# A change to a kernel

A Trainium2 kernel in raw Bass for eight cores. Each change is traced through the code before it is run; then its result is given, and at the end why.

## The inputs

From the reference program:

~~~python
D_MODEL = 1024
BATCH = 1
SEQ = 512
DEPTH = 1
BRANCH_WIDTH = D_MODEL // 2
A_DK = 64
A_DV = 2 * A_DK
A_HEADS = BRANCH_WIDTH // A_DV
A_QK = A_HEADS * 2 * A_DK
B_DK = 64
B_DV = 64
B_HEADS = BRANCH_WIDTH // B_DV
B_GROUPS = 2
B_HPG = B_HEADS // B_GROUPS
CMP_LEN = 32
CMP_STRIDE = 16
SLC_LEN = 64
SLC_TOPK = 16
WIN = 512
PHI_HIDDEN = 256
N_NSA_BRANCH = 3
C_WIDTH = BRANCH_WIDTH
C_WINDOWS = (2, 4, 8, 16)
C_GROUPS = len(C_WINDOWS)
C_GDIM = C_WIDTH // C_GROUPS
N_BRANCH = 3
Q_BLOCK = 128
EPS = 1e-6
NEG_INF = -1e30
BIG = 1e30
SPLIT_SIZES = (A_QK, A_QK, BRANCH_WIDTH, BRANCH_WIDTH,
               B_HEADS * B_DK, N_NSA_BRANCH * 2 * B_GROUPS * B_DK,
               B_HEADS * N_NSA_BRANCH, BRANCH_WIDTH,
               C_WIDTH, C_WIDTH,
               N_BRANCH * D_MODEL)
N_IN = sum(SPLIT_SIZES)
kernel_name = 'hybrid_diff_nsa_pool_block'
_drawn_inputs = setup_inputs
def setup_inputs(seed: int = 0) -> dict:
    key = jax.random.key(seed)
    ks = jax.random.split(key, 20)
    L, D = DEPTH, D_MODEL
    nrm = lambda k, shape, s: jax.random.normal(k, shape, jnp.float32) * s
    return {
        'x': nrm(ks[0], (BATCH, SEQ, D), 1.0),
        'norm_g': 1.0 + nrm(ks[1], (L, D), 0.1),
        'w_in': nrm(ks[2], (L, D, N_IN), D ** -0.5),
        'a_q_g': 1.0 + nrm(ks[3], (L, A_DK), 0.1),
        'a_k_g': 1.0 + nrm(ks[4], (L, A_DK), 0.1),
        'a_lam': nrm(ks[5], (L, 4, A_DK), 0.1),
        'a_subln_g': 1.0 + nrm(ks[6], (L, A_DV), 0.1),
        'b_q_g': 1.0 + nrm(ks[7], (L, B_DK), 0.1),
        'b_k_g': 1.0 + nrm(ks[8], (L, N_NSA_BRANCH, B_DK), 0.1),
        'b_cmp_pos': nrm(ks[9], (L, 2, CMP_LEN, B_DK), 0.1),
        'b_phi_w1': nrm(ks[10], (L, 2, CMP_LEN * B_DK, PHI_HIDDEN), (CMP_LEN * B_DK) ** -0.5),
        'b_phi_w2': nrm(ks[11], (L, 2, PHI_HIDDEN, B_DK), PHI_HIDDEN ** -0.5),
        'c_w': nrm(ks[12], (L, C_GROUPS, C_GDIM, C_GDIM), C_GDIM ** -0.5),
        'c_scale': 1.0 + nrm(ks[13], (L, C_WIDTH), 0.1),
        'w_branch': nrm(ks[14], (L, N_BRANCH, BRANCH_WIDTH, D), BRANCH_WIDTH ** -0.5),
        'w_out': nrm(ks[15], (L, D, D), D ** -0.5),
    }
def setup_inputs(seed=0):
    import zlib
    import numpy as np
    out = dict(_drawn_inputs(seed))
    spreads = {}
    factors = {'a_lam': 17.954, 'b_q_g': 8.0, 'b_k_g': 8.0, 'b_cmp_pos': 6.185, 'a_k_g': 2.889}
    for name, (base, spread) in spreads.items():
        noise = np.random.default_rng([zlib.crc32(name.encode()), seed]).standard_normal(out[name].shape)
        drawn = base * np.exp(spread * noise) if base else spread * noise
        out[name] = __import__('jax').numpy.asarray(drawn.astype(out[name].dtype))
    for name, factor in factors.items():
        out[name] = (out[name] * factor).astype(out[name].dtype)
    return out
~~~

## The kernel

This version passes the check below. Parts that the changes do not touch are left out, as marked.

~~~python
import math
from contextlib import ExitStack
import numpy as np
import concourse.bass as bass
from concourse import mybir
F32, F32R, BF16 = mybir.dt.float32, mybir.dt.float32r, mybir.dt.bfloat16
ALU, ACT, AX = mybir.AluOpType, mybir.ActivationFunctionType, mybir.AxisListType
P = 128
NCORES = 8
EPS, NEG = 1e-6, -1e30
G, HALO = 2, 16
CMP_STRIDE = 16
LAM_INIT = 0.8 - 0.6 * math.exp(-0.3 * 0)
def hybrid_trunk(nc, xT, xoT, xo, gT, qpos, inv_cnt, rows_in, posT, cscaleT, w_in, b_phi_w1, b_phi_w2, c_w,
                 w_branch, w_out, out):
    D, SEQ = xT.shape
    NT, NK = SEQ // P, D // P
    Q = xo.shape[0]
    QH = Q + HALO
    BW = w_branch.shape[1]
    NF = BW // P
    DK = 64
    AH, BH = BW // (2 * DK), BW // DK
    HPG = BH // G
    CP = SEQ // CMP_STRIDE
    NCMP = CP - 1
    CMP_LEN = 2 * CMP_STRIDE
    LP = CMP_LEN // 2
    HID = b_phi_w1.shape[3]
    NH = HID // P
    NG = 3 * BH
    HK = NK // 2
    HALF = HK * BW
    T2_X = 2 * G * SEQ + LP * 2 * G * CP
    N2 = D // BW
    C_AQ, C_AK, C_AV, C_AG, C_BQ = (i * BW for i in range(5))
    C_CMP = 5 * BW
    C_SW = C_CMP + 4 * DK
    C_BBG = C_CMP + 12 * DK
    C_BG = C_BBG + NG
    C_CU, C_CG, C_MG = C_BG + BW, C_BG + 2 * BW, C_BG + 3 * BW
# ... lines 42 to 46 left out
    SCHEDULE = """
# ... lines 48 to 73 left out
    def parse(text):
        return tuple(int(w) if w.isdigit() else w for w in text.split())
    steps = [parse(t) for t in SCHEDULE.split(",")]
    steps = [s if len(s) > 1 else s + (0,) for s in steps]
    CHUNK_COL = {"aq": C_AQ, "ak": C_AK, "av": C_AV, "bq": C_BQ, "ag": C_AG, "bg": C_BG, "cg": C_CG, "sw": C_SW}
    CHUNK_COL.update({f"mg{b}{n}": C_MG + b * D + n * BW for b in range(3) for n in range(N2)})
    def item(name):
        c, _, h = name.partition(".")
# ... lines 82 to 101 left out
    KV_ITEMS = ["sw.0", "sw.1", "av.0", "av.1", "ak.0", "ak.1", "cmp"]
# ... lines 103 to 107 left out
    NKV, NOWN, NX = 2, 7, 4
    def use_step(i, last):
        if i[0] not in KV_ITEMS:
            return steps.index(("own", i[0]))
        if i[0] == "cmp":
            return steps.index(("cmp", last))
        return steps.index(("kv", i[0].split(".")[0], (NT - 1) * last))
    in_order = [s[1] for s in steps if s[0] in ("split", "load")]
    items = [item(n) for n in in_order]
    NAMES = [i[0] for i in items]
    RING = {r: [n for n, i in enumerate(items) if i[4] == r] for r in ("kv", "own")}
# ... lines 119 to 125 left out
    def chunk_of(name):
        return name.split(".")[0]
    chunks = []
# ... lines 129 to 132 left out
    R_CHUNKS = [c for c in chunks if c in CHUNK_COL or c == "bbg"]
# ... lines 134 to 139 left out
    TR_KINDS = ("sums", "ktr", "qtr", "pt", "gtr", "otr", "htr", "phi2", "kctr", "cpt", "mtr")
# ... lines 141 to 144 left out
        elif s[0] in TR_KINDS:
            tr_jobs.append(s)
    def tiles(kind, *names):
        return [(kind, c, t) for c in names for t in range(NT)]
    UNIT_ORDER = list(range(AH, AH + 2 * HPG)) + list(range(AH))
# ... lines 150 to 170 left out
    with ctx:
        def sem(name):
            return ctx.enter_context(nc.semaphore(name))
        def sb(name, shape, dt, c=ctx):
            return c.enter_context(nc.sbuf_tensor(name, shape, dt))
# ... lines 176 to 182 left out
        WT = sb("WT", [P, NT, Q], F32)
        zq, zg = sb("zq", [P, BW], F32), sb("zg", [P, BW], F32)
        kn, sqk = sb("kn", [P, BW], F32), sb("sqk", [P, BW], F32)
        rall = sb("rall", [P, SEQ], F32)
        S = [sb("S0", [P, BW], F32)] + [vB[:, :, :, :].rearrange("p t b n -> p (t b n)")[:, b * BW:(b + 1) * BW] for b in range(2)]
# ... lines 188 to 194 left out
        zb = sb("zb", [Q, NG], F32)
# ... lines 196 to 203 left out
        PT = sb("PT", [P, 2, NT, HPG, P], F32, early)
# ... lines 205 to 212 left out
        acc = sb("acc", [P, BW], F32, late_a)
# ... lines 214 to 226 left out
        X = sb("X", [P, LP, 2, G * CP], F32, early)
# ... lines 228 to 231 left out
        Y = sb("Y", [P, BW], F32, late_h)
        PTc = sb("PTc", [P, HPG, P], F32, late_h)
        xr = sb("xr", [P, BW], F32, late_h)
# ... lines 235 to 238 left out
        PS = ctx.enter_context(nc.psum_tensor("PS", [P, 8, 512], F32))
        B_KV, B_OWN, B_SC, B_TR, B_PVB = 0, 2, 4, 5, 7
        B_PVA = B_KV + kv_tiles.index(("cmp", 0)) % 2
        NROWS = rows_in.shape[0]
# ... lines 243 to 246 left out
        T2f = T2[:, :, :, :].rearrange("p c g s -> p (c g s)")
        zh = T2f[0:G * CP, 0:2 * HID].rearrange("p (c n) -> p c n", c=2)
        HTk = T2f[:, 2 * HID:2 * HID + NH * G * CP].rearrange("p (n r) -> p n r", n=NH)
        o_ = 2 * HID + NH * G * CP
        HTv = T2f[:, o_:o_ + NH * G * P].rearrange("p (n g r b) -> p n g r b", n=NH, g=G, r=HPG)
        o_ += NH * G * P
        Vrep = T2f[:, o_:o_ + P]
        w2 = T2f[:, o_ + 2 * P:o_ + 2 * P + 2 * NH * DK].rearrange("p (c n d) -> p c n d", c=2, n=NH)
        kcn = T2f[0:G * CP, o_ + P:o_ + P + 2 * DK].rearrange("p (a d) -> p a d", a=2)
        rt, ro, rh, r2d = st[:, 0:NT], st[:, NT:NT + 1], st[0:HALO, 66:67], st[:, 67:67 + NT]
        ssk, rk = st[:, 8:24].rearrange("p (a h) -> p a h", a=2), st[:, 24:40].rearrange("p (a h) -> p a h", a=2)
        negmax, rowsum, scl = st[:, 40:42], st[:, 42:44], st[:, 44:46]
# ... lines 259 to 261 left out
        kss, krs = st[:, 64:65], st[:, 65:66]
        raw_in = [sem(f"raw_in{i}") for i in range(NKV)]
        own_in = [sem(f"own_in{i}") for i in range(NOWN)]
        x_in = [sem(f"x_in{i}") for i in range(NX)]
        gcol_in, consts_in, xo_in, inv_in, w2_in, xr_in, stored = (sem(n) for n in (
            "gcol_in", "consts_in", "xo_in", "inv_in", "w2_in", "xr_in", "stored"))
        hi_first, hi_done, lo_pool, lo_dve = sem("hi_first"), sem("hi_done"), sem("lo_pool"), sem("lo_dve")
        used_kv, used_own = sem("used_kv"), sem("used_own")
        pool_consts, dve_consts = sem("pool_consts"), sem("dve_consts")
        hT_hi_done, hT_lo_done, sqx_done, ssum_done = (sem(n) for n in ("hT_hi_done", "hT_lo_done", "sqx_done", "ssum_done"))
        sqo_done, sso_done, mean_done, r_done, rrow_done, ho_done = (sem(n) for n in (
            "sqo_done", "sso_done", "mean_done", "r_done", "rrow_done", "ho_done"))
        diag_done = sem("diag_done")
        kv_made, kn_done, va_done, t2_done = sem("kv_made"), sem("kn_done"), sem("va_done"), sem("t2_done")
        sq_done, ss_done, rk_done = sem("sq_done"), sem("ss_done"), sem("rk_done")
        tr_made, tr_hi, tr_free = sem("tr_made"), sem("tr_hi"), [sem("tr_free0"), sem("tr_free1")]
        own_summed, own_drained, tanh_done, q_normed = sem("own_summed"), sem("own_drained"), sem("tanh_done"), sem("q_normed")
        lam_s, lam_e, gate_t = sem("lam_s"), sem("lam_e"), sem("gate_t")
        scores, maxed, exped, scaled = sem("scores"), sem("maxed"), sem("exped"), sem("scaled")
        top_out, wt_half = sem("top_out"), sem("wt_half")
        wt_done, pv_made, oa_done, ob_done = sem("wt_done"), sem("pv_made"), sem("oa_done"), sem("ob_done")
        o_done, pooled = sem("o_done"), sem("pooled")
        x_pad, x_made = sem("x_pad"), [sem("x_made_dve"), sem("x_made_pool")]
        t2_half, slcwin_made = sem("t2_half"), sem("slcwin_made")
        kc_ss, kc_rs, kc_done = sem("kc_ss"), sem("kc_rs"), sem("kc_done")
        ptc_zero, merged, out_done = sem("ptc_zero"), sem("merged"), sem("out_done")
        dve_link, act_link, pool_link = sem("dve_link"), sem("act_link"), sem("pool_link")
        def slot_of(n):
            ring = items[n][4]
            i = RING[ring].index(n)
            return i, i % (NKV if ring == "kv" else NOWN), (used_kv if ring == "kv" else used_own)
        def view_of(buf, n):
            kt, nc_ = items[n][2:4]
            return buf[:, slot_of(n)[1], 0:kt * nc_].rearrange("p (k n) -> p k n", k=kt)
        def dve_share(size):
            return size // 2
        def wait_used(eng, name):
            i, _, used = slot_of(NAMES.index(name))
            eng.wait_ge(used, i + 1)
        def wait_kv_all_used(eng):
            eng.wait_ge(used_kv, len(KV_ITEMS))
        def wait_loaded(eng, n):
            i, slot, _ = slot_of(n)
            ring, slots = (raw_in, NKV) if items[n][4] == "kv" else (own_in, NOWN)
            eng.wait_ge(ring[slot], 16 * (i // slots + 1))
        HI_DVE = [n for n in RING["kv"] if NAMES[n] in ("sw.0", "sw.1")]
        def wait_hi(eng, n):
            if n in HI_DVE:
                eng.wait_ge(hi_first, HI_DVE.index(n) + 1)
            else:
                eng.wait_ge(hi_done, [m for m in RING["kv"] if m not in HI_DVE].index(n) + 1)
        def wait_split(eng, n):
            eng.wait_ge(lo_pool, slot_of(n)[0] + 1)
            eng.wait_ge(lo_dve, slot_of(n)[0] + 1)
        def last_item(chunk):
            return [n for n in NAMES if chunk_of(n) == chunk][-1]
        def wait_chunk(eng, chunk):
            wait_used(eng, last_item(chunk))
        def own_bank(chunk):
            return PS[:, B_OWN + chunks.index(chunk) % 2, :]
        def own_halves(chunk, ncols):
            b = own_bank(chunk)
            return b[0:Q, 0:ncols], b[Q:2 * Q, 0:ncols]
        def kv_bank(tile):
            return PS[:, B_KV + kv_tiles.index(tile) % 2, :]
        def wait_kv_made(eng, tile):
            eng.wait_ge(kv_made, kv_tiles.index(tile) + 1)
        def wait_kv_drained(eng, n):
            tile = kv_tiles[n]
            if tile in k_tiles:
                eng.wait_ge(kn_done, k_tiles.index(tile) + 1)
            elif tile in v_tiles:
                eng.wait_ge(va_done, v_tiles.index(tile) + 1)
            else:
                eng.wait_ge(t2_done, tile[1] + 1)
        def tr_bank(job):
            return PS[:, B_TR + tr_jobs.index(job) % 2, :]
        def wait_tr_made(eng, job):
            eng.wait_ge(tr_made, tr_jobs.index(job) + 1)
        def free_tr(ins, job):
            ins.then_inc(tr_free[tr_jobs.index(job) % 2], 1)
        def wait_tr_free(eng, job):
            j = tr_jobs.index(job)
            if j >= 2:
                eng.wait_ge(tr_free[j % 2], j // 2)
        def wait_tr_drained(eng, job):
            j = tr_jobs.index(job)
            eng.wait_ge(tr_free[j % 2], j // 2 + 1)
        TRANSPOSED = {"ktd": "ktr", "qtd": "qtr"}
        def hi_jobs(job):
            return [(TRANSPOSED.get(s[0], s[0]),) + s[1:] for s in steps if s[0] in ("ktd", "qtd", "kctr")].index(job)
        def linker(eng, s):
            n = [0]
            def link(ins):
                n[0] += 1
                ins.then_inc(s, 1)
                eng.wait_ge(s, n[0])
            return link
        def sq_no(job):
            return sq_jobs.index(job)
        LAST_A = sc_jobs.index(("sc", AH - 1)) + 1
        GATED = [c for c in chunks if c in ("ag", "bg", "cg", "phi0", "phi1")]
        NORMED = [s[1] for s in steps if s[0] == "qn" or (s[0] == "gate" and s[1] in GATED)]
        DRAINED = [s[1] for s in steps if s[0] == ("gate" if s[1] in GATED else "drain") and s[1] in chunks]
        MGS = [c for c in chunks if c[:2] == "mg"]
        TANHED = [s[1] for s in steps if s[0] == "gate" and (s[1] in GATED or s[1] in MGS)]
        SUMMED = [c for c in chunks if c in ("aq", "bq", "bbg", "ag", "bg", "cg", "phi0", "phi1") or c in MGS]
        def z_of(chunk):
            return {"aq": zq[0:Q, :], "bq": zq[Q:2 * Q, :], "ag": zg[0:Q, :], "bg": zq[0:Q, :], "cg": zg[Q:2 * Q, :]}[chunk]
        def group_pairs(v):
            return v.rearrange("p (a g d) -> p g a d", g=G, d=DK)
        def cu_views(chunk):
            c = int(chunk[2])
            return U4[:, 2 * c:2 * c + 2, :], own_bank(chunk)[:, 0:2 * QH].rearrange("p (g n) -> p g n", g=2)
        def chunk_sum(chunk):
            if chunk in MGS:
                b, n = int(chunk[2]), int(chunk[3])
                t, b_ = own_halves(chunk, BW)
                return S[b][n * Q:(n + 1) * Q, :], t, b_
            if chunk[:2] == "wb":
                t, b_ = own_halves(chunk, BW)
                n = int(chunk[3])
                return (acc, Y, kn)[int(chunk[2])][n * Q:(n + 1) * Q, :], t, b_
            if chunk == "bbg":
                t, b_ = own_halves(chunk, NG)
                return zb[:, :], t, b_
            if chunk[:3] == "phi":
                t, b_ = own_halves(chunk, HID)
                return zh[:, int(chunk[3]), :], t, b_
            t, b_ = own_halves(chunk, BW)
            if chunk in ("bq", "bg"):
                split = [v.rearrange("p (g a d) -> p g a d", g=G, d=DK) for v in (t, b_)]
                return group_pairs(z_of(chunk)), split[0], split[1]
            return z_of(chunk), t, b_
        block = ctx.enter_context(nc.Block())
        @block.sync
        def _(sp):
            def load(n):
                name, view, kt, ncol, ring = items[n]
                i, slot, _ = slot_of(n)
                if ring == "kv":
                    if i >= NKV:
                        wait_split(sp, RING["kv"][i - NKV])
                    sp.dma_start(view_of(raw, n), view).then_inc(raw_in[slot], 16)
                else:
                    if i >= NOWN:
                        sp.wait_ge(used_own, i - NOWN + 1)
                    sp.dma_start(view_of(own, n), view).then_inc(own_in[slot], 16)
            for i in range(NX):
                m = slice(i * NK // NX, (i + 1) * NK // NX)
                sp.dma_start(xall[:, m, :], xT_k[:, m, :]).then_inc(x_in[i], 16)
                if i % 2 == 1:
                    load(i // 2)
            for n in range(2, len(items)):
                if NAMES[n] == "wo0.1":
                    wait_used(sp, "phi1.1")
                    for h in range(N2):
                        sp.dma_start(xr[h * Q:(h + 1) * Q, :], xo[:, h * BW:(h + 1) * BW]).then_inc(xr_in, 16)
                load(n)
            for n in range(N2):
                sp.wait_ge(out_done, n + 1)
                sp.dma_start(out[:, n * BW:(n + 1) * BW], acc[n * Q:(n + 1) * Q, :]).then_inc(stored, 16)
            sp.wait_ge(stored, 16 * N2)
        NCONST = 16 * 4
        def bc(v, shape):
            while len(v.shape) < len(shape):
                v = v.unsqueeze(len(v.shape))
            return v.broadcast_to(shape)
        def blocks_of(eng, c):
            for g in range(G):
                b = T2[:, c, g, :]
                src = bass.AP(b.tensor, b.offset, [list(b.ap[0]), [2, LP], [CMP_STRIDE, NCMP]])
                ins = eng.tensor_tensor(X[:, :, c, g * CP:g * CP + NCMP], src,
                                        bc(pos[:, c * LP:(c + 1) * LP], [P, LP, NCMP]), ALU.add)
            return ins
        @block.gpsimd
        def _(pool):
# ... lines 439 to 450 left out
            pool.sem_inc(pool_consts, 1)
            def power(dst, src, scale, add, p0=0):
                link(pool.tensor_scalar(dst, src, scale, add, ALU.mult, ALU.add))
                return pool.tensor_tensor(dst, dst, half_pow[p0:p0 + dst.shape[0], :].broadcast_to(list(dst.shape)), ALU.pow)
# ... lines 455 to 504 left out
        def _(act):
            link = linker(act, act_link)
            act.dma_start(gcol[:, :], gT).then_inc(gcol_in, 16)
            for step in steps:
                kind, a = step[0], step[1]
                if kind == "x":
                    act.wait_ge(gcol_in, 16)
                    for k in range(a * HK, (a + 1) * HK):
                        if k % (NK // NX) == 0:
                            act.wait_ge(x_in[k * NX // NK], 16)
                        act.activation(hT_hi[:, k, :], xall[:, k, :], ACT.Copy, scale=gcol[:, k:k + 1]).then_inc(hT_hi_done, 1)
                    if a == 0:
                        act.dma_start(xoh[:, :, :], xoT.rearrange("(k p) t -> p k t", p=P)).then_inc(xo_in, 16)
# ... lines 518 to 527 left out
                elif kind == "split" and a not in HI_DVE:
# ... lines 529 to 531 left out
                    if i >= NKV:
                        act.wait_ge(used_kv, i - NKV + 1)
                    act.activation(kv_hi[:, slot, 0:size], raw[:, slot, 0:size], ACT.Copy).then_inc(hi_done, 1)
                elif kind == "sums":
                    act.wait_ge(lam_s, 1)
                    act.activation(lam2, lam2, ACT.Exp).then_inc(lam_e, 1)
                elif kind == "rrow":
                    for i, dst in enumerate((rall[:, :], r_row[:, :])):
                        wait_tr_made(act, ("rrow", i))
                        link(act.activation(dst, tr_bank(("rrow", i))[:, 0:dst.shape[1]], ACT.Copy))
                        act.sem_inc(tr_free[tr_jobs.index(("rrow", i)) % 2], 1)
                    act.sem_inc(rrow_done, 1)
                elif kind == "kd":
                    tile = (a, step[2])
                    wait_kv_made(act, tile)
                    bank = kv_bank(tile)
                    r = rt[:, step[2]:step[2] + 1]
                    if a != "ak":
                        act.wait_ge(r_done, 1)
                    if a == "av":
                        act.activation(vA[:, step[2], :], bank, ACT.Copy, scale=r).then_inc(va_done, 1)
                        continue
                    parts = bank.rearrange("p (b v n) -> p b v n", b=2, v=2)
                    if a == "sw":
                        act.activation(vB[:, step[2], :, :], parts[:, :, 1, :], ACT.Copy, scale=r)
                    j = sq_no(tile)
                    if j >= 1:
                        act.wait_ge(ss_done, j)
                    if a == "ak":
                        act.activation(sqk[:, :], bank, ACT.Square).then_inc(sq_done, 1)
                    else:
                        act.activation(sqk[:, 0:2 * P].rearrange("p (b n) -> p b n", b=2), parts[:, :, 0, :],
                                       ACT.Square).then_inc(sq_done, 1)
                elif kind == "ktd":
                    step = ("ktr",) + step[1:]
                    wait_tr_made(act, step)
                    ks, nb = (KA_hi, AH) if a == "ak" else (KB_hi, 2)
                    t = step[2]
                    if a == "ak":
                        act.wait_ge(slcwin_made, 1)
                    act.activation(ks[:, :, t * P:(t + 1) * P], tr_bank(step)[:, 0:nb * P].rearrange("p (b s) -> p b s", b=nb),
                                   ACT.Copy).then_inc(tr_hi, 1)
                elif kind == "drain":
                    if a[:2] not in ("wo", "cu", "cw"):
                        wait_chunk(act, a)
                        if a == "bg":
                            wait_tr_drained(act, ("qtr", "aq"))
                        dst, top, _ = chunk_sum(a)
                        if a in MGS and a[2] != "0":
                            act.wait_ge(slcwin_made, 1)
                        if a in R_CHUNKS:
                            act.wait_ge(r_done, 1)
                            act.activation(dst, top, ACT.Copy, scale=ro[0:Q, :]).then_inc(top_out, 1)
                        else:
                            act.activation(dst, top, ACT.Copy).then_inc(top_out, 1)
                elif kind == "qs":
                    act.wait_ge(own_summed, SUMMED.index(a) + 1)
                    j = sq_no(step)
                    if j >= 1:
                        act.wait_ge(ss_done, j)
                    p0 = 0 if a == "aq" else Q
                    act.activation(sqk[p0:p0 + Q, :], z_of(a), ACT.Square).then_inc(sq_done, 1)
                elif kind == "gate":
                    if a in GATED:
                        act.wait_ge(own_summed, SUMMED.index(a) + 1)
                        z = chunk_sum(a)[0] if a[:3] == "phi" else z_of(a)
                        act.activation(own_bank(a)[0:Q, 0:z.shape[1]], z, ACT.Tanh, scale=0.5).then_inc(tanh_done, 1)
                    elif a in MGS:
                        act.wait_ge(own_summed, SUMMED.index(a) + 1)
                        z = chunk_sum(a)[0]
                        act.activation(z, z, ACT.Tanh, scale=0.5).then_inc(tanh_done, 1)
                    elif a == "bbg":
                        act.wait_ge(own_summed, SUMMED.index(a) + 1)
                        n = HPG * 3
                        for g in range(G):
                            ins = act.activation(G3[g * Q:(g + 1) * Q, :, :].rearrange("p a j -> p (a j)"),
                                                 zb[:, g * n:(g + 1) * n], ACT.Tanh, scale=0.5)
                        ins.then_inc(gate_t, 1)
                elif kind == "qtd":
# ... lines 611 to 613 left out
                    src = tr_bank(step)[:, 0:4 * Q].rearrange("p (u q) -> p u q", u=4)
                    act.activation(Q_hi[0:Q, u0:u0 + 4, 0:Q], src[0:Q], ACT.Copy)
                    act.activation(Q_hi[Q:2 * Q, u0:u0 + 4, Q:2 * Q], src[Q:2 * Q], ACT.Copy).then_inc(tr_hi, 1)
                elif kind == "mx":
                    act.wait_ge(maxed, sc_jobs.index(("sc", a)) + 1)
# ... lines 619 to 626 left out
                elif kind == "ptd" and units[a][0] == "A":
# ... lines 628 to 631 left out
                    act.activation(WT[:, :, :], tr_bank(step).rearrange("p (k m q) -> p k m q", k=NT, m=2)[:, :, 0, :],
                                   ACT.Copy).then_inc(wt_half, 1)
                elif kind == "ptd":
                    step = ("pt", a)
# ... lines 636 to 666 left out
                elif kind == "cmpd":
                    act.wait_ge(t2_half, a + 1)
                    act.activation(T2[DK:P, a, :, 0:SEQ - 1], T2[0:DK, a, :, 1:SEQ], ACT.Copy).then_inc(t2_done, 1)
                elif kind == "xb":
                    if a == 1:
# ... lines 672 to 700 left out
        def _(dve):
            link = linker(dve, dve_link)
            def low(dst, src, hi):
                return dve.tensor_tensor(dst, src, hi.bitcast(F32), ALU.subtract)
            for step in steps:
# ... lines 706 to 751 left out
                elif kind == "sums":
# ... lines 753 to 758 left out
                    dve.wait_ge(lam_e, 1)
                    link(dve.tensor_scalar(fac[Q:2 * Q, :], lam2[Q:2 * Q, 1:2], lam2[Q:2 * Q, 0:1], -LAM_INIT, ALU.subtract, ALU.add))
                elif kind == "rdiag":
                    dve.wait_ge(r_done, 1)
                    dve.tensor_tensor(diag, ident[:, :].unsqueeze(1).broadcast_to([P, NT, P]), bc(rt, [P, NT, P]), ALU.mult)
                    dve.tensor_scalar(diag_own[0:Q, HALO:QH], ident[0:Q, 0:Q], ro[0:Q, :], None, ALU.mult)
                    link(dve.tensor_scalar(diag_own[0:HALO, 0:HALO], ident[0:HALO, 0:HALO], rh, None, ALU.mult))
                    dve.sem_inc(diag_done, 1)
                elif kind == "ks":
# ... lines 768 to 772 left out
                    dve.reduce_sum(ssk[:, j % 2, 0:nh], sqk[:, 0:nh * DK].rearrange("p (h d) -> p h d", d=DK), AX.X).then_inc(ss_done, 1)
                elif kind == "kn":
                    tile = (a, step[2])
                    j, m = sq_no(tile), k_tiles.index(tile)
                    dve.wait_ge(rk_done, j + 1)
                    if m >= 1:
                        wait_tr_made(dve, ("ktr",) + k_tiles[m - 1])
                    bank = kv_bank(tile)
                    if a == "ak":
                        dve.tensor_tensor(kn[:, :].rearrange("p (h d) -> p h d", d=DK), bank.rearrange("p (h d) -> p h d", d=DK),
                                          bc(rk[:, j % 2, :], [P, BH, DK]), ALU.mult).then_inc(kn_done, 1)
                    else:
                        v = kn[:, 0:2 * P].rearrange("p (b g d) -> p b g d", b=2, d=DK)
                        src = bank.rearrange("p (b v g d) -> p b v g d", b=2, v=2, d=DK)
                        for b in range(2):
                            ins = dve.tensor_tensor(v[:, b], src[:, b, 0], bc(rk[:, j % 2, b * G:(b + 1) * G], [P, G, DK]), ALU.mult)
                        link(ins)
                        dve.tensor_tensor(v, v, kgain[:, 1:3, :].unsqueeze(2).broadcast_to([P, 2, G, DK]), ALU.mult).then_inc(kn_done, 1)
                elif kind == "ktd":
                    step = ("ktr",) + step[1:]
                    dve.wait_ge(tr_hi, hi_jobs(step) + 1)
                    hi, lo, nb = (KA_hi, KA_lo, AH) if a == "ak" else (KB_hi, KB_lo, 2)
                    sl = slice(step[2] * P, (step[2] + 1) * P)
                    free_tr(low(lo[:, :, sl], tr_bank(step)[:, 0:nb * P].rearrange("p (b s) -> p b s", b=nb), hi[:, :, sl]), step)
                elif kind == "drain":
                    if a[:2] not in ("wo", "cu", "cw"):
                        dve.wait_ge(top_out, [c for c in chunks if c[:2] not in ("wo", "cu", "cw")].index(a) + 1)
                        dst, _, bot = chunk_sum(a)
                    if a in SUMMED:
                        if a in R_CHUNKS:
                            for d, b in ([(dst[:, g], bot[:, g]) for g in range(G)] if a in ("bq", "bg") else [(dst, bot)]):
                                ins = dve.scalar_tensor_tensor(d, b, ro[Q:2 * Q, :], d, ALU.mult, ALU.add)
                            ins.then_inc(own_summed, 1)
                        else:
                            dve.tensor_tensor(dst, bot, dst, ALU.add).then_inc(own_summed, 1)
                        dve.wait_ge(own_summed, SUMMED.index(a) + 1)
                        if a not in GATED:
                            dve.sem_inc(own_drained, 1)
                    elif a[:2] == "cu":
                        u, src = cu_views(a)
                        wait_chunk(dve, a)
                        dve.wait_ge(scores, LAST_A)
                        dve.wait_ge(rrow_done, 1)
                        link(dve.tensor_tensor(u, src, r_row[:, :].unsqueeze(1).broadcast_to([P, 2, QH]), ALU.mult))
                        dve.sem_inc(own_drained, 1)
                    elif a == "cw":
                        wait_chunk(dve, a)
                        wait_tr_drained(dve, ("gtr", "cg"))
                        src = own_bank(a)[:, 0:NF * Q].rearrange("p (g t) -> p g t", g=NF)
                        link(dve.tensor_tensor(oCf[:, :, :], src, gCT[:, :, :], ALU.mult))
                        dve.sem_inc(own_drained, 1)
                        dve.sem_inc(o_done, 1)
                    elif a[:2] == "wb":
                        link(dve.tensor_tensor(dst, bot, dst, ALU.add))
                        dve.sem_inc(own_drained, 1)
                    else:
                        n = int(a[2])
                        rows_ = slice(n * Q, (n + 1) * Q)
                        wait_chunk(dve, a)
                        top, bot = own_halves(a, BW)
                        dve.wait_ge(xr_in, 16 * N2)
                        link(dve.tensor_tensor(acc[rows_, :], top, xr[rows_, :], ALU.add))
                        dve.tensor_tensor(acc[rows_, :], bot, acc[rows_, :], ALU.add).then_inc(out_done, 1)
                elif kind == "qs":
                    j = sq_no(step)
                    p0 = 0 if a == "aq" else Q
                    dve.wait_ge(sq_done, j + 1)
                    dve.wait_ge(rk_done, j - 1)
                    dve.reduce_sum(ssk[p0:p0 + Q, j % 2, :], sqk[p0:p0 + Q, :].rearrange("p (h d) -> p h d", d=DK),
                                   AX.X).then_inc(ss_done, 1)
                elif kind == "gate":
                    if a in GATED:
                        z = chunk_sum(a)[0] if a[:3] == "phi" else z_of(a)
                        dve.wait_ge(tanh_done, TANHED.index(a) + 1)
                        link(dve.scalar_tensor_tensor(z, own_bank(a)[0:Q, 0:z.shape[1]], 1.0, z, ALU.add, ALU.mult))
                        dve.sem_inc(own_drained, 1)
                        dve.sem_inc(q_normed, 1)
                elif kind == "qn":
                    j = sq_no(("qs", a))
                    p0 = 0 if a == "aq" else Q
                    z = z_of(a).rearrange("p (h d) -> p h d", d=DK)
                    dve.wait_ge(rk_done, j + 1)
                    link(dve.tensor_tensor(z, z, bc(rk[p0:p0 + Q, j % 2, :], [Q, BH, DK]), ALU.mult))
                    if a == "aq":
                        link(dve.tensor_tensor(z, z, again[0:Q, :].unsqueeze(1).broadcast_to([Q, BH, DK]), ALU.mult))
                    dve.sem_inc(q_normed, 1)
                elif kind == "qtd":
                    step = ("qtr",) + step[1:]
# ... lines 861 to 865 left out
                elif kind == "gates":
                    v = G3[:, :, :].rearrange("p a j -> p (a j)")
                    dve.wait_ge(gate_t, 1)
                    link(dve.tensor_scalar(v, v, 1.0, 0.5, ALU.add, ALU.mult))
                    link(dve.tensor_tensor(G3[:, :, 0], G3[:, :, 0], hascmp.broadcast_to([P, HPG]), ALU.mult))
                elif kind == "mx":
# ... lines 872 to 882 left out
                elif kind == "ptd" and units[a][0] == "A":
                    step = ("pt", a)
                    dve.wait_ge(wt_half, a + 1)
                    src = tr_bank(step).rearrange("p (k m q) -> p k m q", k=NT, m=2)
                    link(dve.tensor_tensor(WT[:, :, :], WT[:, :, :], src[:, :, 1, :], ALU.add))
# ... lines 888 to 953 left out
                elif kind == "ob":
                    dve.wait_ge(pv_made, AH + 1)
                    wait_tr_drained(dve, ("gtr", "bg"))
                    o = PS[:, B_PVB, :].rearrange("p (a g q) -> p a g q", a=HPG, g=G)
                    for g in range(G):
# ... lines 959 to 962 left out
                elif kind in ("merge", "merge1"):
# ... lines 964 to 966 left out
                    for n in ns:
                        dve.wait_ge(tanh_done, TANHED.index(f"mg{b}{n}") + 1)
                    link(dve.scalar_tensor_tensor(y, S[b][rows_, :], 1.0, y, ALU.add, ALU.mult))
                    if b:
# ... lines 971 to 973 left out
        def _(pe):
            pe.wait_ge(pool_consts, 1)
            def stationary(name, k):
                c = chunk_of(name)
                half = int(name.split(".")[1]) if "." in name else 0
                if c[:3] == "phi":
                    return X[:, half * LP // 2 + k, int(c[3]), :]
                if c[:2] == "wb":
                    return oT[int(c[2])][:, k, :]
                if c[:2] == "wo":
                    return mT[:, half * HK + k, :]
                return ho[:, half * HK + k, HALO:QH]
            def own_piece(name):
                n, c = NAMES.index(name), chunk_of(name)
                w = view_of(own, n)
                kt, ncol = items[n][2:4]
                first, last = name in (c, f"{c}.0"), name == last_item(c)
                bank = own_bank(c)
                wait_loaded(pe, n)
                if first:
                    if chunks.index(c) >= 2:
                        pe.wait_ge(own_drained, DRAINED.index(chunks[chunks.index(c) - 2]) + 1)
                    if c[:2] == "wb":
                        if c[2] == "0":
                            wait_tr_drained(pe, ("otr", 0))
# ... lines 999 to 1002 left out
                    elif c[:3] == "phi":
                        pe.wait_ge(x_pad, 1)
                        pe.wait_ge(x_made[int(c[3])], 1)
                    elif c == "cw":
                        pe.wait_ge(pooled, 1)
                    elif c[:2] != "wo":
                        pe.wait_ge(ho_done, 1)
                if c[:2] == "wo":
                    wait_tr_drained(pe, ("mtr", int(name.split(".")[1])))
                if c[:2] == "cu":
                    for g in range(2):
                        for k in range(kt):
                            ins = pe.matmul(bank[:, g * QH:(g + 1) * QH], w[:, k, g * P:(g + 1) * P], ho[:, k, :],
                                            start=k == 0, stop=k == kt - 1)
                elif c == "cw":
                    for g in range(NF):
                        ins = pe.matmul(bank[:, g * Q:(g + 1) * Q], w[:, g, :], L2[:, g, 0:Q], start=True, stop=True)
                else:
                    for k in range(kt):
                        o = bank[0:Q, 0:ncol] if k % 2 == 0 else bank[Q:2 * Q, 0:ncol]
                        ins = pe.matmul(o, stationary(name, k), w[:, k, :], start=first and k < 2, stop=last and k >= kt - 2)
                ins.then_inc(used_own, 1)
            def three(o, s, m, start, stop):
                pe.matmul(o, s[0], m[0], start=start, stop=False)
                pe.matmul(o, s[0], m[1], start=False, stop=False)
                return pe.matmul(o, s[1], m[0], start=False, stop=stop)
            def transposes(step, views, idn):
                wait_tr_free(pe, step)
                n = views[0].shape[0]
                for i, v in enumerate(views):
                    ins = pe.transpose(tr_bank(step)[0:v.shape[1], i * n:(i + 1) * n], v, idn)
                ins.then_inc(tr_made, 1)
            def blocks(z, n):
                return [z[:, i * P:(i + 1) * P] for i in range(n)]
            def value_a(h):
                pe.wait_ge(wt_done, h + 1)
                pe.wait_ge(va_done, NT)
                pe.wait_ge(t2_half, 1)
                for kt in range(NT):
                    ins = pe.matmul(PS[0:Q, B_PVA, h * P:(h + 1) * P], WT[:, kt, :], vA[:, kt, h * P:(h + 1) * P],
                                    start=kt == 0, stop=kt == NT - 1)
                ins.then_inc(pv_made, 1)
            id0, id1 = ident[0:Q, 0:Q], ident[Q:2 * Q, Q:2 * Q]
            for step in steps:
# ... lines 1047 to 1049 left out
                elif kind == "sums":
                    bank = tr_bank(step)
                    pe.wait_ge(sso_done, 1)
                    pe.matmul(bank[:, 2 * NT:2 * NT + 2], sso[:, 0:2 * Q], ones[:, 0:2], start=True, stop=True)
                    pe.matmul(bank[0:HALO, 2 * NT + 2:2 * NT + 4], sso[:, 2 * Q:2 * Q + HALO], ones[:, 0:2], start=True, stop=True)
                    pe.wait_ge(ssum_done, 1)
                    for t in range(NT):
                        ins = pe.matmul(bank[:, 2 * t:2 * t + 2], rall[:, t * P:(t + 1) * P], ones[:, 0:2], start=True, stop=True)
                    ins.then_inc(tr_made, 1)
                elif kind == "rrow":
# ... lines 1060 to 1102 left out
                elif kind == "qtr":
                    pe.wait_ge(q_normed, NORMED.index(a) + 1)
                    transposes(step, blocks(z_of(a), 4), id0 if a == "aq" else id1)
                elif kind == "gtr":
                    pe.wait_ge(q_normed, NORMED.index(a) + 1)
                    transposes(step, blocks(z_of(a), 4), id0 if a == "bg" else id1)
                elif kind == "sc":
# ... lines 1110 to 1113 left out
                    wait_tr_drained(pe, ("ktr", "ak" if u == "A" else "sw", NT - 1))
                    wait_tr_drained(pe, ("qtr", "aq" if u == "A" else "bq"))
                    pe.wait_ge(dve_consts, 1)
                    k = [v[:, uk if u == "A" else uk - AH, :] for v in ((KA_hi, KA_lo) if u == "A" else (KB_hi, KB_lo))]
# ... lines 1118 to 1150 left out
                elif kind == "htr":
                    pe.wait_ge(q_normed, NORMED.index("phi1") + 1)
                    transposes(step, [zh[:, c, n * P:(n + 1) * P] for c in range(2) for n in range(NH)], ident[0:G * CP, 0:G * CP])
                elif kind == "phi2":
# ... lines 1155 to 1171 left out
def rows_of(a_q_g, a_k_g, b_q_g, b_k_g, a_subln_g, a_lam):
    return np.ascontiguousarray(np.concatenate([v.reshape(-1) for v in (a_q_g, a_k_g, b_q_g, b_k_g, a_subln_g, a_lam)]))
def kernel(x, norm_g, w_in, a_q_g, a_k_g, a_lam, a_subln_g, b_q_g, b_k_g, b_cmp_pos, b_phi_w1, b_phi_w2, c_w, c_scale,
           w_branch, w_out):
    from concourse.bass_utils import run_bass_kernel_spmd
    S, D = x.shape[1:]
# ... lines 1178 to 1204 left out
    args = [nc.dram_tensor(n, list(maps[0][n].shape), F32, kind="ExternalInput").ap() for n in names]
    args.append(nc.dram_tensor("out", [q, D], F32, kind="ExternalOutput").ap())
# ... lines 1207 to 1210 left out
~~~

## The check

Each version is built for the chip and then run in the instruction-level simulator with its race detector on. The run must end, and the outputs must be finite and agree with the reference within bounds. A version can fail by a data race, a semaphore race, a deadlock, NaN or inf, wrong values, a read of memory that it has not written, or a refusal by the build. The simulator fills memory that was never written with NaN and refuses most reads of bytes that still belong to an earlier tile.

## Change 1, to the kernel above

~~~diff
--- before.py
+++ after.py
@@ -275,10 +275,10 @@
         kv_made, kn_done, va_done, t2_done = sem("kv_made"), sem("kn_done"), sem("va_done"), sem("t2_done")
         sq_done, ss_done, rk_done = sem("sq_done"), sem("ss_done"), sem("rk_done")
         tr_made, tr_hi, tr_free = sem("tr_made"), sem("tr_hi"), [sem("tr_free0"), sem("tr_free1")]
-        own_summed, own_drained, tanh_done, q_normed = sem("own_summed"), sem("own_drained"), sem("tanh_done"), sem("q_normed")
+        wb_out, own_summed, own_drained, tanh_done, q_normed = sem("wb_out"), sem("own_summed"), sem("own_drained"), sem("tanh_done"), sem("q_normed")
         lam_s, lam_e, gate_t = sem("lam_s"), sem("lam_e"), sem("gate_t")
         scores, maxed, exped, scaled = sem("scores"), sem("maxed"), sem("exped"), sem("scaled")
-        top_out, wt_half = sem("top_out"), sem("wt_half")
+        wt_half = sem("wt_half")
         wt_done, pv_made, oa_done, ob_done = sem("wt_done"), sem("pv_made"), sem("oa_done"), sem("ob_done")
         o_done, pooled = sem("o_done"), sem("pooled")
         x_pad, x_made = sem("x_pad"), [sem("x_made_dve"), sem("x_made_pool")]
@@ -319,9 +319,8 @@
             wait_used(eng, last_item(chunk))
         def own_bank(chunk):
             return PS[:, B_OWN + chunks.index(chunk) % 2, :]
-        def own_halves(chunk, ncols):
-            b = own_bank(chunk)
-            return b[0:Q, 0:ncols], b[Q:2 * Q, 0:ncols]
+        def own_top(chunk, ncols):
+            return own_bank(chunk)[0:Q, 0:ncols]
         def kv_bank(tile):
             return PS[:, B_KV + kv_tiles.index(tile) % 2, :]
         def wait_kv_made(eng, tile):
@@ -376,23 +375,22 @@
         def chunk_sum(chunk):
             if chunk in MGS:
                 b, n = int(chunk[2]), int(chunk[3])
-                t, b_ = own_halves(chunk, BW)
-                return S[b][n * Q:(n + 1) * Q, :], t, b_
+                t = own_top(chunk, BW)
+                return S[b][n * Q:(n + 1) * Q, :], t
             if chunk[:2] == "wb":
-                t, b_ = own_halves(chunk, BW)
+                t = own_top(chunk, BW)
                 n = int(chunk[3])
-                return (acc, Y, kn)[int(chunk[2])][n * Q:(n + 1) * Q, :], t, b_
+                return (acc, Y, kn)[int(chunk[2])][n * Q:(n + 1) * Q, :], t
             if chunk == "bbg":
-                t, b_ = own_halves(chunk, NG)
-                return zb[:, :], t, b_
+                t = own_top(chunk, NG)
+                return zb[:, :], t
             if chunk[:3] == "phi":
-                t, b_ = own_halves(chunk, HID)
-                return zh[:, int(chunk[3]), :], t, b_
-            t, b_ = own_halves(chunk, BW)
+                t = own_top(chunk, HID)
+                return zh[:, int(chunk[3]), :], t
+            t = own_top(chunk, BW)
             if chunk in ("bq", "bg"):
-                split = [v.rearrange("p (g a d) -> p g a d", g=G, d=DK) for v in (t, b_)]
-                return group_pairs(z_of(chunk)), split[0], split[1]
-            return z_of(chunk), t, b_
+                return group_pairs(z_of(chunk)), t.rearrange("p (g a d) -> p g a d", g=G, d=DK)
+            return z_of(chunk), t
         block = ctx.enter_context(nc.Block())
         @block.sync
         def _(sp):
@@ -576,14 +574,23 @@
                         wait_chunk(act, a)
                         if a == "bg":
                             wait_tr_drained(act, ("qtr", "aq"))
-                        dst, top, _ = chunk_sum(a)
+                        dst, top = chunk_sum(a)
                         if a in MGS and a[2] != "0":
                             act.wait_ge(slcwin_made, 1)
                         if a in R_CHUNKS:
                             act.wait_ge(r_done, 1)
-                            act.activation(dst, top, ACT.Copy, scale=ro[0:Q, :]).then_inc(top_out, 1)
+                            for d, t_ in ([(dst[:, g], top[:, g]) for g in range(G)] if a in ("bq", "bg") else [(dst, top)]):
+                                ins = act.activation(d, t_, ACT.Copy, scale=ro[0:Q, :])
                         else:
-                            act.activation(dst, top, ACT.Copy).then_inc(top_out, 1)
+                            ins = act.activation(dst, top, ACT.Copy)
+                        if a in SUMMED:
+                            ins.then_inc(own_summed, 1)
+                            act.wait_ge(own_summed, SUMMED.index(a) + 1)
+                        else:
+                            link(ins)
+                            act.sem_inc(wb_out, 1)
+                        if a not in GATED:
+                            act.sem_inc(own_drained, 1)
                 elif kind == "qs":
                     act.wait_ge(own_summed, SUMMED.index(a) + 1)
                     j = sq_no(step)
@@ -795,19 +802,8 @@
                     sl = slice(step[2] * P, (step[2] + 1) * P)
                     free_tr(low(lo[:, :, sl], tr_bank(step)[:, 0:nb * P].rearrange("p (b s) -> p b s", b=nb), hi[:, :, sl]), step)
                 elif kind == "drain":
-                    if a[:2] not in ("wo", "cu", "cw"):
-                        dve.wait_ge(top_out, [c for c in chunks if c[:2] not in ("wo", "cu", "cw")].index(a) + 1)
-                        dst, _, bot = chunk_sum(a)
                     if a in SUMMED:
-                        if a in R_CHUNKS:
-                            for d, b in ([(dst[:, g], bot[:, g]) for g in range(G)] if a in ("bq", "bg") else [(dst, bot)]):
-                                ins = dve.scalar_tensor_tensor(d, b, ro[Q:2 * Q, :], d, ALU.mult, ALU.add)
-                            ins.then_inc(own_summed, 1)
-                        else:
-                            dve.tensor_tensor(dst, bot, dst, ALU.add).then_inc(own_summed, 1)
-                        dve.wait_ge(own_summed, SUMMED.index(a) + 1)
-                        if a not in GATED:
-                            dve.sem_inc(own_drained, 1)
+                        pass
                     elif a[:2] == "cu":
                         u, src = cu_views(a)
                         wait_chunk(dve, a)
@@ -823,16 +819,13 @@
                         dve.sem_inc(own_drained, 1)
                         dve.sem_inc(o_done, 1)
                     elif a[:2] == "wb":
-                        link(dve.tensor_tensor(dst, bot, dst, ALU.add))
-                        dve.sem_inc(own_drained, 1)
+                        dve.wait_ge(wb_out, [c for c in chunks if c[:2] == "wb"].index(a) + 1)
                     else:
                         n = int(a[2])
                         rows_ = slice(n * Q, (n + 1) * Q)
                         wait_chunk(dve, a)
-                        top, bot = own_halves(a, BW)
                         dve.wait_ge(xr_in, 16 * N2)
-                        link(dve.tensor_tensor(acc[rows_, :], top, xr[rows_, :], ALU.add))
-                        dve.tensor_tensor(acc[rows_, :], bot, acc[rows_, :], ALU.add).then_inc(out_done, 1)
+                        dve.tensor_tensor(acc[rows_, :], own_bank(a)[0:Q, 0:BW], xr[rows_, :], ALU.add).then_inc(out_done, 1)
                 elif kind == "qs":
                     j = sq_no(step)
                     p0 = 0 if a == "aq" else Q
@@ -1019,8 +1012,7 @@
                         ins = pe.matmul(bank[:, g * Q:(g + 1) * Q], w[:, g, :], L2[:, g, 0:Q], start=True, stop=True)
                 else:
                     for k in range(kt):
-                        o = bank[0:Q, 0:ncol] if k % 2 == 0 else bank[Q:2 * Q, 0:ncol]
-                        ins = pe.matmul(o, stationary(name, k), w[:, k, :], start=first and k < 2, stop=last and k >= kt - 2)
+                        ins = pe.matmul(bank[0:Q, 0:ncol], stationary(name, k), w[:, k, :], start=first and k == 0, stop=last and k == kt - 1)
                 ins.then_inc(used_own, 1)
             def three(o, s, m, start, stop):
                 pe.matmul(o, s[0], m[0], start=start, stop=False)
~~~

### Trace

**Step 1. The hunks in order.**
- Semaphores: `wb_out` is new and `top_out` is gone.
- `own_halves` becomes `own_top`, partitions 0:Q of bank 2 or 3.
- `chunk_sum` returns two values instead of three.
- ACT drain: it writes the whole sum from the top half. It then increments `own_summed` (SUMMED chunks) or `act_link` plus `wb_out` (wb chunks), and `own_drained` when the chunk is not GATED.
- DVE drain: SUMMED becomes `pass`, wb becomes one wait on `wb_out`, and wo becomes one add from the bank into `acc`.
- PE: every k matmul goes to `bank[0:Q, 0:ncol]`, with start on k == 0 of the first piece and stop on the last.

**Step 2. Is the new accumulation right?**
Q is SEQ/8 = 64, so rows 0:64 cover quadrants 0 and 1. For a chunk in two halves over K = 1024, piece `.0` has k = 0..3 and starts at k = 0. Piece `.1` has `first` false, so all its matmuls accumulate. Over K = 1024 this gives eight addends in one region. The Trainium skill's PSUM page says a `first_mm` clears the bank's bits over the written quadrants, and nothing else is open in that bank. Part of `own_piece` is left out, but the printed loop is complete. Each output fits one 2 KiB bank. The sum equals top plus bottom from before, up to rounding.

**Step 3. Are the ACT operands legal and correct?**
For aq, `dst` is `zq[0:Q]` and the scale is `ro[0:Q, :]`, matching the 64 rows of the bank. For bq, `dst[:, g]` is a slice of `zq[Q:2Q]` permuted by `group_pairs`. `top[:, g]` comes from the split `(g a d)`. Both are [64, a, d], and the old DVE code paired `dst[:, g]` with `bot[:, g]`, split the same way. An fp32 read of PSUM by ACT into SBUF is allowed. With two activations only the second increments. ACT's queue is strict FIFO, so the wait on the second covers the first. No fault here.

**Step 4. Do the readers of the sums still wait on their writer?**
- qs and gate on ACT: `act.wait_ge(own_summed, SUMMED.index(a) + 1)`. ACT is now the only incrementer and already waited in the drain.
- DVE `qs` follows `sq_done`, and the DVE gate follows `tanh_done`; both come after ACT's sum.
- G3 is read after `gate_t`, and merge waits on `tanh_done` for its `mg` operand.
- For wb, `link(ins)` then `sem_inc(wb_out, 1)` comes after completion. DVE waits for index + 1: 1 for the first wb chunk, 6 for the last. A single engine increments, in order.

The data of the sums is covered.

**Step 5. Is the wo path sound?**
`acc[rows_, :] = own_bank(a)[0:Q, 0:BW] + xr[rows_, :]`. It has one PSUM input and waits on `wait_chunk` and `xr_in`. For n = 1 the output is on partitions 64:128 with PSUM input from 0:64. The removed top-half add had that same arrangement, and it does not put two SBUF inputs in different quadrants. The store waits for `out_done` n + 1. This path holds.

**Step 6. Who increments `own_drained` now?**
Writers on ACT: `if a not in GATED: act.sem_inc(own_drained, 1)`, for aq, bq, bbg, the six mg and the six wb.
Writers on DVE: the `cu` branch, the `cw` branch, and the gate branch for ag, bg, cg, phi0 and phi1.
Before the change all of these were on DVE, in step order. The count therefore named a prefix of DRAINED.
The reader is `pe.wait_ge(own_drained, DRAINED.index(chunks[chunks.index(c) - 2]) + 1)`. It takes the count as a position in one order, while two queues now supply it.

**Step 7. Can the increments come out of order?**
Let X be a chunk that DVE drains in one own bank, Y the next chunk (other bank), drained by ACT, and Z the one after, in X's bank. Call X's place in DRAINED d, so PE waits for d + 1 before Z. Before X the count is d.
PE made Y without waiting for X, since Y's wait names the chunk before X. ACT does `wait_chunk(act, Y)`, the activation, its self-wait, and `own_drained` += 1. The count is d + 1.
X's DVE drain may still be pending. For cu, DVE stands at `dve.wait_ge(scores, LAST_A)` and `dve.wait_ge(rrow_done, 1)`, then multiplies out of `own_bank`. For a gated X, DVE stands behind its earlier queue items before the multiply by `own_bank(a)[0:Q]`.
PE's wait passes on Y's increment and Z's first matmul may write the bank that DVE is to read.

**Step 8. Does anything close that gap?**
For a gated X, ACT passes its tanh before Y's drain, but that orders ACT ahead of DVE's multiply, not after it. For cu, ACT's drain branch excludes `cu`, so ACT runs past it with no wait. The drain of Y waits on PE's `used_own` only, plus `slcwin_made` for later mg, `r_done`, or `qtr aq` for bg. None of these names X's drain. The reverse also exists: Y's increment on DVE may land before X's on ACT.
SCHEDULE is left out, so which neighbours form the pair is not shown. A particular pair may be ordered through some other chain, such as a transposition that DVE drains. All mixed pairs being ordered that way would need every switch between the five gated, the cu and cw chunks and the fifteen ACT chunks to be covered.

**Step 9. Is sharing one semaphore safe elsewhere?**
`tr_free` is also incremented by ACT (`rrow`) and by DVE. There is one semaphore per bank, and PE waits for `j // 2` before refilling, so only one increment per bank is outstanding. `own_drained` is one semaphore over two banks, so two increments can be outstanding at once. That protection is missing here.

**Step 10. Hang?**
The total number of increments is unchanged, one per chunk as before. ACT's new self-waits are on its own completed instructions. DVE's `wb_out` wait needs ACT's drain at the same step, as `top_out` did. No cycle shows.

**Step 11. Weighing.**
Sums, operands and readiness hold. The fault is `own_drained`: ACT and DVE both feed it with no order between them, and PE's threshold can be met by the wrong increment. The consequence could be a PE write against a DVE read in banks 2 and 3. The semaphore ambiguity precedes that data race and exists even on schedules where the timing happens to be kind. The forecast is a semaphore race, with a bank race as the next possibility.

Verdict before the run: it fails with a semaphore race (chance of passing: 7 in 100).

### Result

The version failed with a semaphore race.

~~~text
SemaphoreRace: DVE (I-1035) increments semaphore 152:own_drained from 17 to 18 and is not ordered after PE (I-2024)'s wait for it >= 17, which can be met by Activation (I-615) (incremented it to 17) and also by this update: on hardware the wait may pass after either.
~~~

## Trying a fix

Steps 6 to 8 found this: Activation (I-615) raises `own_drained` to 17, DVE (I-1035) to 18, and PE (I-2024) waits for 17 with nothing ordering them. A repair needs one incrementing queue; DVE, waiting for ACT at each drain, restores order for every reader.

~~~diff
--- before.py
+++ after.py
@@ -590,6 +590,4 @@
                             link(ins)
                             act.sem_inc(wb_out, 1)
-                        if a not in GATED:
-                            act.sem_inc(own_drained, 1)
                 elif kind == "qs":
                     act.wait_ge(own_summed, SUMMED.index(a) + 1)
@@ -804,5 +802,7 @@
                 elif kind == "drain":
                     if a in SUMMED:
-                        pass
+                        dve.wait_ge(own_summed, SUMMED.index(a) + 1)
+                        if a not in GATED:
+                            dve.sem_inc(own_drained, 1)
                     elif a[:2] == "cu":
                         u, src = cu_views(a)
@@ -821,4 +821,5 @@
                     elif a[:2] == "wb":
                         dve.wait_ge(wb_out, [c for c in chunks if c[:2] == "wb"].index(a) + 1)
+                        dve.sem_inc(own_drained, 1)
                     else:
                         n = int(a[2])
~~~

Every `own_drained` increment again comes from DVE in step order, each after ACT's completed sum, so PE's old thresholds name the right drains. The waits on `own_summed` and `wb_out` sit where DVE formerly waited for `top_out`, and ACT awaits nothing new, so no cycle is expected. ACT alone still sums. What remains is a left-out reader that relied on DVE having written the sums, or a fault the first one hid; both look unlikely. Chance of passing: 88 in 100.

The patched version passed the check.

The run confirms the patched version in the simulator (not run on a chip). The patch cures the fault but holds DVE at ACT's drains; the wait for GATED chunks guards no increment there. Not "A repair needs one incrementing queue": a semaphore per own bank, as `tr_free` has, could also serve. Not "each after ACT's completed sum": cu and cw are drained by DVE. Not "ACT alone still sums": PE accumulates, and DVE adds `xr`.

## Why change 1 failed

PE waits for `DRAINED.index(...) + 1`, so a count must name a prefix of one ordered list. That holds when the increments are ordered among themselves, or when each possible early one is ordered after the wait. Before the change DVE's single queue in step order supplied the first.

A chip could be harmed where nothing else orders the drain: an early pass can then let PE write the bank that ACT or DVE still reads. The PSUM page says a PE write against a read of one bank and quadrant raises `PSUM_COLLISION` and gives wrong data. Not run on a chip.

The trace in hindsight. Steps 6 and 7 decided it. The message fits step 7's main case and also the reverse that step 8 adds; without the chunks' names and SCHEDULE it does not tell which of the two increments PE needs. Step 10 is loose in "one per chunk as before": the wo chunks never increment `own_drained`, before or after; the unchanged total holds. Step 8's doubt whether some mixed pair is unordered rested on the left-out SCHEDULE, and the message settles it. The bank race of step 11 was not reported. The patched version puts all `own_drained` increments back on DVE behind the drains.

To carry over. When a drain moves to another engine, check every semaphore it increments whose waiter uses the count as an index into one ordered list. If another engine still increments it, look for what orders the two queues before trusting the threshold.
